# A change to a kernel

A Trainium2 kernel in Tile for eight cores. Each change is traced through the code before it is run; then its result is given, and at the end why.

## The inputs

From the reference program:

~~~python
D_MODEL = 1024
BATCH = 1
SEQ = 512
DEPTH = 1
CTX_LEN = 256
GRID_W = 64
ATTN_HEADS = 8
ATTN_KV_HEADS = 2
ATTN_GROUP = ATTN_HEADS // ATTN_KV_HEADS
HEAD_DIM = 128
ROPE_AXIS_DIM = HEAD_DIM // 2
ROPE_THETA = 10000.0
Q_BLOCK = 128
GDN_HEADS = 8
GDN_DK = 128
GDN_DV = 128
GDN_CHUNK = 64
SHORT_CONV = 3
D_FF = 2816
FFN_CONV = 3
NORM_EPS = 1e-6
ATTN_Q_W = ATTN_HEADS * HEAD_DIM
ATTN_KV_W = ATTN_KV_HEADS * HEAD_DIM
GDN_QK_W = GDN_HEADS * GDN_DK
GDN_V_W = GDN_HEADS * GDN_DV
GDN_CONV_W = 2 * GDN_QK_W + GDN_V_W
IN_SPLITS = (ATTN_KV_W, ATTN_KV_W, GDN_CONV_W, 2 * GDN_HEADS, 2 * GDN_HEADS, ATTN_Q_W, GDN_V_W, 2 * D_MODEL)
CTX_COLS = 2 * ATTN_KV_W + GDN_CONV_W + 4 * GDN_HEADS
IN_COLS = CTX_COLS + ATTN_Q_W + GDN_V_W + 2 * D_MODEL
kernel_name = 'hybrid_gqa_gdn_convffn_prefix_block'
_drawn_inputs = setup_float32
def setup_float32(seed: int = 0) -> dict:
    key = jax.random.key(0)
    ks = jax.random.split(key, 22)
    f32 = jnp.float32
    def dense(k, shape, fan_in, s=1.0):
        return s * (fan_in ** -0.5) * jax.random.normal(k, shape, f32)
    dt = jnp.exp(jax.random.uniform(ks[10], (DEPTH, 2, GDN_HEADS), f32,
                                    minval=math.log(1e-3), maxval=math.log(1e-1)))
    return {
        'x': jax.random.normal(ks[0], (BATCH, SEQ, D_MODEL), f32),
        'c': jax.random.normal(ks[1], (BATCH, D_MODEL), f32),
        'ctx': jax.random.normal(ks[2], (BATCH, CTX_LEN, D_MODEL), f32),
        'c_ctx': jax.random.normal(ks[3], (D_MODEL,), f32),
        'w_mod': dense(ks[4], (DEPTH, D_MODEL, 6 * D_MODEL), D_MODEL, 0.5),
        'b_mod': 0.02 * jax.random.normal(ks[5], (DEPTH, 6 * D_MODEL), f32),
        'w_in': dense(ks[6], (DEPTH, D_MODEL, IN_COLS), D_MODEL),
        'q_norm_w': 1.0 + 0.05 * jax.random.normal(ks[7], (DEPTH, HEAD_DIM), f32),
        'k_norm_w': 1.0 + 0.05 * jax.random.normal(ks[8], (DEPTH, HEAD_DIM), f32),
        'conv_qkv_w': dense(ks[9], (DEPTH, SHORT_CONV, GDN_CONV_W), SHORT_CONV),
        'a_log': jnp.log(jax.random.uniform(ks[11], (DEPTH, 2, GDN_HEADS), f32, minval=1.0, maxval=16.0)),
        'dt_bias': dt + jnp.log(-jnp.expm1(-dt)),
        'gdn_norm_w': 1.0 + 0.05 * jax.random.normal(ks[12], (DEPTH, GDN_DV), f32),
        'w_pa': dense(ks[13], (DEPTH, ATTN_Q_W, D_MODEL), ATTN_Q_W),
        'w_pd': dense(ks[14], (DEPTH, GDN_V_W, D_MODEL), GDN_V_W),
        'w_out': dense(ks[15], (DEPTH, D_MODEL, D_MODEL), D_MODEL),
        'w_up': dense(ks[16], (DEPTH, D_MODEL, 2 * D_FF), D_MODEL),
        'ffn_conv_w': dense(ks[17], (DEPTH, FFN_CONV, 2 * D_FF), FFN_CONV),
        'ffn_conv_b': 0.02 * jax.random.normal(ks[18], (DEPTH, 2 * D_FF), f32),
        'w_down': dense(ks[19], (DEPTH, D_FF, D_MODEL), D_FF),
        'final_norm_w': 1.0 + 0.05 * jax.random.normal(ks[20], (D_MODEL,), f32),
    }
def setup_float32(seed=0):
    import zlib
    import numpy as np
    out = dict(_drawn_inputs(seed))
    spreads = {}
    factors = {'ctx': 5.821,
     'c_ctx': 3.131,
     'b_mod': 2.933,
     'q_norm_w': 8.0,
     'k_norm_w': 8.0,
     'gdn_norm_w': 8.0,
     'ffn_conv_b': 8.0}
    for name, (base, spread) in spreads.items():
        noise = np.random.default_rng([zlib.crc32(name.encode()), seed]).standard_normal(out[name].shape)
        drawn = base * np.exp(spread * noise) if base else spread * noise
        out[name] = jnp.asarray(drawn.astype(out[name].dtype))
    for name, factor in factors.items():
        out[name] = (out[name] * factor).astype(out[name].dtype)
    return out
def setup_inputs():
    return {k: jnp.asarray(v).astype(jnp.bfloat16) for k, v in setup_float32(0).items()}
~~~

## The kernel

This version passes the check below. Parts that the changes do not touch are left out, as marked.

~~~python
import numpy as np
import ml_dtypes
import concourse.bass as bass
from concourse import mybir
BF = mybir.dt.bfloat16
F32 = mybir.dt.float32
ALU = mybir.AluOpType
ACTF = mybir.ActivationFunctionType
AX = mybir.AxisListType
GROUPS = [list(range(8))]
EPS = 1e-6
ARENA = 206 * 1024
def input_shard_spec():
    r = ("core_a", "core_b", "hbm")
    return {
        "a_log": (None, None, r),
        "dt_bias": (None, None, r),
        "w_down": (None, r, None),
    }
def _consts():
    i = np.arange(128)
    ident = np.eye(128)
# ... lines 23 to 28 left out
    for d in range(2):
        col = (i % 2) == d
        tgt = i + (1 if d == 0 else -1)
        blocks.append(ident - ((i[None, :] == tgt[:, None]) & col[:, None]))
    for d in range(2):
        for lv in range(1, 7):
            b = 1 << lv
            cols = i[((i // b) % 2) == d]
            tgt = (cols // b) + (1 if d == 0 else -1)
            blocks.append((i[:, None] == cols[None, :]).astype(np.float64) - ((i[:, None] // b) == tgt[None, :]))
    cb = np.concatenate(blocks, axis=1).astype(ml_dtypes.bfloat16)
    pair = ((i[:, None] % 64) == (i[None, :] % 64)).astype(np.float32)
# ... lines 41 to 43 left out
    cid = np.tile(np.arange(64, dtype=np.float32), rows)
# ... lines 45 to 47 left out
    C = np.stack([cos, cos], axis=2).reshape(n, 128)
    S = np.stack([-sin, sin], axis=2).reshape(n, 128)
    C = C.reshape(4, 128, 128).transpose(1, 0, 2).reshape(128, 512)
    S = S.reshape(4, 128, 128).transpose(1, 0, 2).reshape(128, 512)
    cf = np.concatenate([pair, C, S], axis=1).astype(np.float32)
    return cb, cf
class Arena:
    def __init__(self, pool, size):
        self.pool, self.size, self.used, self.peak, self.where = pool, size, [], 0, {}
    def tile(self, shape, dt, name, a, b, at=None):
        n = int(np.prod(shape[1:])) * (4 if dt == F32 else 2)
# ... lines 59 to 68 left out
        assert off + n <= self.size, (name, n, off, a, b)
        self.used.append((off, n, a, b, name))
        self.peak = max(self.peak, off + n)
        self.where[name] = off
        return self.pool.tile(list(shape), dt, name=name, offset=off)
def kernel(tc, ins, outs):
# ... lines 75 to 78 left out
    eye_d = nc.inline_tensor(np.eye(8).astype(ml_dtypes.bfloat16), name="eyeconst")
    x = ins["x"][0]
    ctx = ins["ctx"][0]
    w_in = ins["w_in"][0]
    w_mod = ins["w_mod"][0]
    w_up = ins["w_up"][0]
    out = outs[0][0]
    A = nc.scalar
    V = nc.vector
    G = nc.gpsimd
    S = nc.sync
    PE = nc.tensor
    pid = S.partition_id()
    vpid = V.partition_id()
    from contextlib import ExitStack
    with ExitStack() as es:
        sb = es.enter_context(tc.sbuf_pool(name="sb", bufs=1))
        ps = es.enter_context(tc.psum_pool(name="ps", bufs=5))
        pf = es.enter_context(tc.psum_pool(name="pf", bufs=3))
        ar = Arena(sb, ARENA)
        def T(name, shape, dt=BF, st=None, to=None, at=None):
            return ar.tile(shape, dt, name, st, st if to is None else to, at)
        NOSYNC = mybir.DependencyInfo(mybir.DependencyClass.NoSync, mybir.DependencyReason.DATA)
        phase = {"pre": None, "cur": []}
        def table(name):
            pre = A.preload_act_table_set(name)
            for i_ in phase["cur"]:
                tc.add_manual_dep(pre.ins, i_.ins.name, NOSYNC, reason="act table order")
            phase["pre"], phase["cur"] = pre, [pre]
        def act(*a, **k):
            i_ = A.activation(*a, **k)
            tc.add_manual_dep(i_.ins, phase["pre"].ins.name, NOSYNC, reason="act table order")
            phase["cur"].append(i_)
            return i_
        SILU_SET, LNEXP, EXPT = "silu_and_others", "natural_log_exp_and_others", "exp_and_others"
        epsc = {}
        def eps_col(v):
            return epsc[v][:]
        def rpow(out_, in_):
            n = in_.shape[1]
            return G.tensor_tensor(out_, in_, eps_col(-0.5)[0:in_.shape[0]].to_broadcast([in_.shape[0], n]), ALU.pow)
        def chain(*ins_):
            for a_, b_ in zip(ins_, ins_[1:]):
                tc.add_manual_dep(b_.ins, a_.ins.name, NOSYNC, reason="engine order")
        def rsqrt(out_, in_, scale, eps, st):
            src = T(f"rsq{nc.next_id()}", [128, in_.shape[1]], F32, st, st + 1)
            return V.tensor_scalar(src[:], in_, scale, eps, ALU.mult, ALU.add), rpow(out_, src[:])
        def sigmoid_tile(out_, in_, tmp):
            act(tmp, in_, ACTF.Exp, scale=-1.0)
            act(tmp, tmp, ACTF.Ln, bias=eps_col(1.0))
            act(out_, tmp, ACTF.Exp, scale=-1.0)
        def PS(shape=(128, 512), dt=F32):
            return ps.tile(list(shape), dt, name="psg", tag="psg")
        def PF(shape=(128, 512), dt=F32):
            return pf.tile(list(shape), dt, name="psf", tag="psf")
        def a2a(dst, src, stream):
            with tc.collective(replica_groups=GROUPS, shared_outs=[dst], sems=1, stream=stream) as cc:
                (rv,) = cc.sems
                inc = cc.remote_dma_broadcast_einops(dst, src, remote_sem=rv, rearrange="R p S f -> S p R f")
                cc.wait_inc(rv, inc, acquire=[dst])
        def ag(dst, src, stream):
            with tc.collective(replica_groups=GROUPS, shared_outs=[dst], sems=1, stream=stream) as cc:
                (rv,) = cc.sems
                inc = cc.remote_dma_broadcast_einops(dst, src, remote_sem=rv, repeat="R p f -> S p R f")
                cc.wait_inc(rv, inc, acquire=[dst])
        rowsc = T("rowsc", [16, 128], BF, 0)
        A.dma_start(out=rowsc[0:8, :], in_=ins["c"][0].rearrange("(a f) -> a f", f=128))
        A.dma_start(out=rowsc[8:16, :], in_=ins["c_ctx"][:].rearrange("(a f) -> a f", f=128))
        cb = T("cb", [128, 256], BF, 0, 9)
        A.dma_start(out=cb[:], in_=cb_d[:, 0:256])
        xt = [T(f"xt{i}", [128, 1024], BF, 0) for i in range(6)]
        XORD = [2, 3, 4, 5, 0, 1]
        def xload(i):
            S.dma_start(out=xt[i][:], in_=ctx[128 * i:128 * i + 128, :] if i < 2 else x[128 * i - 256:128 * i - 128, :])
        for i in XORD[:2]:
            xload(i)
        wm1 = T("wm1", [128, 8, 256], BF, 0)
        S.dma_start(out=wm1[:], in_=w_mod[:, bass.ds(pid * 256, 256)].rearrange("(k p) c -> p k c", p=128))
        rowsb = T("rowsb", [48, 128], BF, 0)
        S.dma_start(out=rowsb[:], in_=ins["b_mod"][0].rearrange("(a f) -> a f", f=128))
        rowsw = T("rowsw", [9, 128], BF, 0)
        for j in range(3):
            S.dma_start(out=rowsw[3 * j:3 * j + 3, :],
                        in_=ins["conv_qkv_w"][0][:, bass.ds(pid * 128 + 1024 * j, 128)])
        for i in XORD[2:]:
            xload(i)
        def wload(name, off, to):
            t = T(name, [128, 8, 128], BF, 0, to)
            i_ = S.dma_start(out=t[:], in_=w_in[:, bass.ds(off, 128)].rearrange("(k p) c -> p k c", p=128))
            if name != "wgk":
                held(i_)
            return t
        wgk = wload("wgk", pid * 128 + 1536, 1)
        hold = []
        def held(i_):
            if hold:
                tc.add_manual_dep(i_.ins, hold[0].ins.name, NOSYNC, reason="load order")
            else:
                hold.append(i_)
            return i_
        wdb32 = T("wdb32", [128, 8, 32], BF, 0, 1)
        held(S.dma_start(out=wdb32[:], in_=w_in[:, 3584:3616].rearrange("(k p) c -> p k c", p=128)))
        oneh = T("oneh", [128, 8], BF, 0, 1)
        held(S.dma_start(out=oneh[:], in_=eye_d[bass.ds(pid, 1), :].partition_broadcast(128)))
        al = T("al", [128, 2], BF, 0, 2)
        held(S.dma_start(out=al[:], in_=ins["a_log"][0].rearrange("a b -> (a b)").partition_broadcast(128)))
        dtb = T("dtb", [128, 2], BF, 0, 2)
        held(S.dma_start(out=dtb[:], in_=ins["dt_bias"][0].rearrange("a b -> (a b)").partition_broadcast(128)))
        wgv = wload("wgv", pid * 128 + 2560, 1)
        cm = T("cm", [128, cb_np.shape[1] - 256], BF, 0, 4)
        held(S.dma_start(out=cm[:], in_=cb_d[:, 256:cb_np.shape[1]]))
        wgq = wload("wgq", pid * 128 + 512, 4)
        wz = wload("wz", pid * 128 + 4640, 4)
        kvh = pid // 4
        waq = wload("waq", pid * 128 + 3616, 4)
        wak = wload("wak", kvh * 128, 4)
        wav = wload("wav", kvh * 128 + 256, 4)
        pairt = T("pairt", [128, 128], F32, 0, 9)
        held(S.dma_start(out=pairt[:], in_=cf_d[:, 0:128]))
        ctabt = T("ctabt", [128, 512], F32, 0, 4)
        held(S.dma_start(out=ctabt[:], in_=cf_d[:, 128:640]))
        stabt = T("stabt", [128, 512], F32, 0, 4)
        held(S.dma_start(out=stabt[:], in_=cf_d[:, 640:1152]))
        qw = T("qw", [128, 128], BF, 0, 4)
        held(S.dma_start(out=qw[:], in_=ins["q_norm_w"][0].partition_broadcast(128)))
        kw = T("kw", [128, 128], BF, 0, 4)
        held(S.dma_start(out=kw[:], in_=ins["k_norm_w"][0].partition_broadcast(128)))
        gnw = T("gnw", [128, 128], BF, 0, 4)
        held(S.dma_start(out=gnw[:], in_=ins["gdn_norm_w"][0].partition_broadcast(128)))
        xs = T("xs", [128, 512], BF, 0, 6)
        for h in range(2):
            held(S.dma_start(out=xs[64 * h:64 * h + 64, :], in_=x[bass.ds(pid * 64, 64), 512 * h:512 * h + 512]))
        wm2 = T("wm2", [128, 8, 512], BF, 0, 4)
        held(S.dma_start(out=wm2[:], in_=w_mod[:, bass.ds(pid * 512 + 2048, 512)].rearrange("(k p) c -> p k c", p=128)))
        rows2 = T("rows2", [8, 352], BF, 0, 6)
        FT = [(0, 128), (128, 128), (256, 96)]
        for gv in range(2):
            held(S.dma_start(out=rows2[4 * gv:4 * gv + 3, :], in_=ins["ffn_conv_w"][0][:, bass.ds(pid * 352 + 2816 * gv, 352)]))
            held(S.dma_start(out=rows2[4 * gv + 3:4 * gv + 4, :], in_=ins["ffn_conv_b"][0:1, bass.ds(pid * 352 + 2816 * gv, 352)]))
        fwb = T("fwb", [128, 512], BF, 0, 9)
        for h in range(2):
            held(S.dma_start(out=fwb[64 * h:64 * h + 64, :],
                        in_=ins["final_norm_w"][512 * h:512 * h + 512].partition_broadcast(64)))
        def bigload(name, src, a, b, at=None):
            t = T(name, [128, 8, 1024], BF, a, b, at)
            held(S.dma_start(out=t[:], in_=src.rearrange("(k p) c -> p k c", p=128)))
            return t
# ... lines 226 to 230 left out
        def lvmask(d, lv):
            o = 768 + (d * 6 + lv - 1) * 64
            return cm[:, o:o + 64]
# ... lines 234 to 248 left out
        def transp(out_ap, in_ap):
            PE.transpose(out_ap, in_ap, ident)
        table(LNEXP)
        c_ps = PS((128, 16), BF)
        PE.transpose(c_ps[:], rowsc[:], ident[0:16, 0:16])
        cT = T("cT", [128, 16], BF, 0, 5)
        csg = T("csg", [128, 16], F32, 0)
        sigmoid_tile(csg[:], c_ps[:], csg[:])
        cT_w = V.tensor_tensor(cT[:], csg[:], c_ps[:], ALU.mult)
        cT2 = cT[:].rearrange("p (v k) -> p v k", v=2)
        m1_ps = PF((128, 4))
        for j in range(2):
            for k in range(8):
# ... lines 262 to 265 left out
        m1a = T("m1a", [128, 8, 4], F32, 0)
        ag(m1a[:], m1s[:], "m1")
        SYNC = mybir.DependencyInfo(mybir.DependencyClass.Sync, mybir.DependencyReason.DATA)
        tc.add_manual_dep(hold[0].ins, m1s_w.ins.name, SYNC, reason="the modulation gather goes first")
        sm_ps = PF((128, 64), BF)
        PE.transpose(sm_ps[:, 0:48], rowsb[:], ident[0:48, 0:48])
        smT = T("smT", [128, 48], F32, 0, 5)
        sm_w = V.tensor_copy(smT[:], sm_ps[:, 0:48])
        cw_ps = PF((128, 16), BF)
        PE.transpose(cw_ps[:, 0:9], rowsw[:], ident[0:9, 0:9])
        cwT = T("cwT", [128, 9], F32, 0, 2)
# ... lines 277 to 285 left out
        xl_ps = [PS((128, 2, 512), BF) for _ in range(4)]
        xc_ps = [PS((128, 4, 256), BF), PF((128, 4, 256), BF)]
        vq, pq, scq = [], [], []
        for n_, i in enumerate(XORD):
            if n_ == 5:
                A.activation(sqb[:, 0:512], xt[i][:, 0:512], ACTF.Square, accum_out=ssx[:, i:i + 1])
                vq.append(V.scalar_tensor_tensor(sq[:, 0:512], xt[i][:, 512:1024], 1.0, xt[i][:, 512:1024], ALU.mult, ALU.mult, accum_out=ssh[:]))
                vq.append(V.tensor_tensor(ssx[:, i:i + 1], ssx[:, i:i + 1], ssh[:], ALU.add))
            elif n_ == 1:
                vq.insert(0, V.scalar_tensor_tensor(sq[:], xt[i][:], 1.0, xt[i][:], ALU.mult, ALU.mult, accum_out=ssx[:, i:i + 1]))
            else:
                A.activation(sqb[:], xt[i][:], ACTF.Square, accum_out=ssx[:, i:i + 1])
            v_, p_ = rsqrt(rx[:, i:i + 1], ssx[:, i:i + 1], 1.0 / 1024, EPS, 0)
            vq.append(v_)
            pq.append(p_)
            vq += scq
            if n_ == 1:
# ... lines 303 to 314 left out
        for d in range(2):
            yt_c.append(G.tensor_copy(Yt[d][:].rearrange("p l u f -> p (l u) f"), ident.unsqueeze(1).to_broadcast([128, 36, 128])))
        hT = T("hT", [128, 8, 768], BF, 0, 4)
        mod1 = T("mod1", [128, 16, 2], F32, 0)
        mod1_w = V.tensor_tensor(mod1[:], m1a[:].rearrange("p r (j v) -> p (r j) v", j=2),
# ... lines 320 to 322 left out
        for q in range(4):
            for k in (2 * q, 2 * q + 1):
                o_, i_ = hT[:, k, 256:768], xl_ps[q][:, k % 2, :]
                if q % 2 == 0:
                    V.tensor_scalar(o_, i_, mod1[:, 8 + k, 0:1], mod1[:, k, 0:1], ALU.mult, ALU.add)
                else:
                    A.activation(o_, i_, ACTF.Identity, bias=mod1[:, k, 0:1], scale=mod1[:, 8 + k, 0:1])
        for k in range(8):
            o_, i_ = hT[:, k, 0:256], xc_ps[k // 4][:, k % 4, :]
            if k < 3:
                A.activation(o_, i_, ACTF.Identity, bias=mod1[:, k, 1:2], scale=mod1[:, 8 + k, 1:2])
            else:
                ht_w = V.tensor_scalar(o_, i_, mod1[:, 8 + k, 1:2], mod1[:, k, 1:2], ALU.mult, ALU.add)
        wdb = T("wdb", [128, 8, 4], BF, 0, 1)
        wdbt = T("wdbt", [128, 8, 4, 8], BF, 0, 1)
        wdbt_w = G.tensor_tensor(wdbt[:].rearrange("p k g h -> p (k g) h"), wdb32[:].rearrange("p k (g h) -> p (k g) h", h=8),
                        oneh[:].unsqueeze(1).to_broadcast([128, 32, 8]), ALU.mult)
        with nc.allow_low_precision(reason="one-hot selection"):
            chain(ht_w, V.tensor_reduce(wdb[:], wdbt[:], AX.X, ALU.add))
        chain(*pq, wdbt_w, *yt_c)
        db_ps = PF((128, 24))
        for i in range(6):
            for k in range(8):
                PE.matmul(db_ps[:, 4 * i:4 * i + 4], hT[:, k, 128 * i:128 * i + 128], wdb[:, k, :],
                          start=(k == 0), stop=(k == 7))
        def proj_col(w, tok0, n, P=PS):
            t = P((128, n))
            for k in range(8):
                PE.matmul(t[:], w[:, k, :], hT[:, k, tok0:tok0 + n], start=(k == 0), stop=(k == 7))
            return t
        V.tensor_copy(xkl[:, 1:513], proj_col(wgk, 256, 512)[:])
# ... lines 354 to 363 left out
        for i_ in (V.tensor_copy(dtf[:], dtb[:]), V.tensor_copy(alf[:], al[:])):
            tc.add_manual_dep(i_.ins, ht_w.ins.name, NOSYNC, reason="after the modulation")
# ... lines 366 to 368 left out
        V.tensor_tensor(dan[:], dan[:], dav[:], ALU.min)
        act(sp[:], dan[:], ACTF.Exp)
        act(sp[:], sp[:], ACTF.Ln, bias=eps_col(1.0))
        V.scalar_tensor_tensor(sp[:], dav[:], 0.0, sp[:], ALU.max, ALU.add)
        act(nega[:], alf[:], ACTF.Exp)
        for d in range(2):
            V.tensor_scalar(la[:, d, :], sp[:, d, :], nega[:, d:d + 1], -1.0, ALU.mult, ALU.mult)
        lbeta = T("lbeta", [128, 2, 6], F32, 1, 2)
        act(lbeta[:], db3[:, 0:2, :], ACTF.Exp, scale=-1.0)
        act(lbeta[:], lbeta[:], ACTF.Ln, bias=eps_col(1.0))
        act(beta[:], lbeta[:], ACTF.Exp, scale=-1.0)
        HALF = [[0, 1, 2], [3, 4, 5]]
        table(EXPT)
        def conv_tok(xl, xc, j0, chunks, P=PS):
            t = P((128, len(chunks), 128))
            for n_, c in enumerate(chunks):
                src, o = (xc, c * 128) if c < 2 else (xl, (c - 2) * 128)
                for j in range(3):
                    PE.matmul(t[:, n_, :], src[:, o + j:o + j + 128], dg[:, j0 + j, :], start=(j == 0), stop=(j == 2))
            return t
        A.copy(xvl[:, 1:513], proj_col(wgv, 256, 512, PF)[:])
        A.copy(xvc[:, 1:257], proj_col(wgv, 0, 256, PF)[:])
        kraw = T("kraw", [128, 6, 128], BF, 1, 4)
        vv = T("vv", [128, 6, 128], BF, 1, 4)
# ... lines 393 to 398 left out
        def silu_conv(dst, xl, xc, j0, chunks, P=PS):
            y = conv_tok(xl, xc, j0, chunks, P)
            a, b = chunks[0], chunks[-1] + 1
            act(tnh[:, a:b, :], y[:], ACTF.Tanh)
            V.scalar_tensor_tensor(dst[:, a:b, :], tnh[:, a:b, :], 1.0, y[:], ALU.add, ALU.mult)
        for chunks in HALF:
# ... lines 405 to 420 left out
        HALF = [[0, 1, 2], [3, 4, 5]]
# ... lines 422 to 428 left out
        ecols = T("ecols", [128, 36], F32, 1, 4)
        act(ecols[:], cols[:], ACTF.Exp)
        egam = ecols[:, 0:12].rearrange("p (d c) -> p d c", d=2)
        gl = ecols[:, 12:24].rearrange("p (d c) -> p d c", d=2)
# ... lines 433 to 437 left out
        for d in range(2):
            V.tensor_tensor(lst[d][:], strict[d].unsqueeze(1).to_broadcast([128, 6, 128]),
                            la[:, d, :].unsqueeze(2).to_broadcast([128, 6, 128]), ALU.mult)
            for chunks in HALF:
                t = PS((128, 3, 128))
                a, b = chunks[0], chunks[-1] + 1
                for n_, c in enumerate(chunks):
                    PE.matmul(t[:, n_, :], lst[d][:, c, :], tri[d], start=True, stop=True)
                act(dec[d][:, a:b, :], t[:], ACTF.Exp)
                for c in chunks:
                    V.scalar_tensor_tensor(decb[d][:, c, :], dec[d][:, c, :], beta[:, d, c:c + 1], strict[1 - d], ALU.mult, ALU.mult)
        STR = [(0, 0), (1, 0), (0, 3), (1, 3)]
        def half(ap, lv, sel):
            return ap.rearrange("p (m two b) -> p m two b", two=2, b=1 << lv)[:, :, sel, :]
        def halfu(ap, lv, sel):
            return ap.rearrange("p u (m two b) -> p u m two b", two=2, b=1 << lv)[:, :, :, sel, :]
        TB = [T(f"TB{s}", [128, 2, 3, 128], BF, 2, 4) for s in range(4)]
        Tm = [TB[s][:, 0, :, :] for s in range(4)]
        TT = [TB[s][:, 1, :, :] for s in range(4)]
        def TTc(d, c):
            return TT[d + 2 * (c // 3)][:, c % 3, :]
        def both(s, lv, sc):
            ap = TB[s][:]
            b = 1 << lv
            return bass.AP(ap.tensor, ap.offset + sc * b,
                           [list(ap.ap[0]), [384 + (1 - 2 * sc) * b, 2], [2 * b, 192 // b], [1, b]])
        ATI = [T(f"ATI{s}", [128, 3, 128], BF, 2, 3) for s in range(4)]
# ... lines 465 to 472 left out
        for chunks in HALF:
            silu_conv(vv, xvl, xvc, 6, chunks, PF)
        Q = [PS((128, 2, 3, 64)) for s in range(4)]
        for lv in range(1, 7):
# ... lines 477 to 491 left out
            for s, (d, u0) in enumerate(STR):
                if lv < 6:
                    A.copy(both(s, lv, d), Q[s][:].rearrange("p w u (m b) -> p w (u m) b", b=b))
                else:
                    inv_end = A.copy(halfu(TT[s], lv, 1 - d), Q[s][:, 1, :, :].rearrange("p u (m b) -> p u m b", b=b))
        A.copy(xql[:, 1:513], proj_col(wgq, 256, 512)[:])
        for d in range(2):
            t = PS()
            for l in range(4):
                PE.matmul(t[:, 128 * l:128 * l + 128], la[:, d, 2 + l:3 + l].to_broadcast([128, 128]), tri[d],
                          start=True, stop=True)
            act(Erow[d][:], t[:], ACTF.Exp)
        qps = PS()
        for j in range(3):
            PE.matmul(qps[:], dg[:, j, :], xql[:, j:j + 512], start=(j == 0), stop=(j == 2))
        qT = T("qT", [128, 512], BF, 2, 4)
        qsg = T("qsg", [128, 512], F32, 2, 4)
        act(qsg[:], qps[:], ACTF.Tanh)
        V.scalar_tensor_tensor(qT[:], qsg[:], 1.0, qps[:], ALU.add, ALU.mult)
        rk = T("rk", [128, 6], F32, 2, 4)
# ... lines 512 to 540 left out
        for l in range(4):
            PE.matmul(t[:, l, :], khT[:, 2 + l, :], qT[:, 128 * l:128 * l + 128], start=True, stop=True)
        for d in range(2):
            V.tensor_tensor(pT[d][:].rearrange("p (l f) -> p l f", l=4), t[:], decm[d][:], ALU.mult)
        qE = [T(f"qE{d}", [128, 512], BF, 3, 4) for d in range(2)]
        for d in range(2):
            G.tensor_tensor(qE[d][:], qT[:], Erow[d][:], ALU.mult)
        UW = [T(f"UW{d}", [128, 6, 256], BF, 4) for d in range(2)]
        ORD = [[0, 1, 2, 3, 4, 5], [1, 0, 5, 4, 3, 2]]
        for pr in range(3):
            for d in range(2):
                xp = PS((128, 2, 256))
                cs = ORD[d][2 * pr:2 * pr + 2]
                for n_, c in enumerate(cs):
                    PE.matmul(xp[:, n_, 0:128], TTc(d, c), v2[:, c, :], start=True, stop=True)
                    PE.matmul(xp[:, n_, 128:256], TTc(d, c), ek[d][:, c, :], start=True, stop=True)
                for n_, c in enumerate(cs):
                    if d == 0 and pr < 2:
                        V.tensor_scalar(UW[d][:, c, :], xp[:, n_, :], brk[:, d, c:c + 1], None, ALU.mult)
                    else:
                        A.mul(UW[d][:, c, :], xp[:, n_, :], brk[:, d, c:c + 1])
        MT = [T(f"MT{d}", [128, 6, 128], BF, 4) for d in range(2)]
        st = [[None] * 6 for _ in range(2)]
        for d in range(2):
            mp = PS((128, 4, 128))
            for n_ in range(4):
                c = ORD[d][1 + n_]
                PE.matmul(mp[:, n_, :], UW[d][:, c, 128:256], kd[d][:, c, :], start=True, stop=True)
            for n_ in range(4):
                c = ORD[d][1 + n_]
                V.scalar_tensor_tensor(MT[d][:, c, :], ident, gl[:, d, c:c + 1], mp[:, n_, :], ALU.mult, ALU.subtract)
        for step in range(5):
            for d in range(2):
                c = ORD[d][step]
                sp_ = PS((128, 128))
                PE.matmul(sp_[:], kd[d][:, c, :], UW[d][:, c, 0:128], start=True, stop=(step == 0))
                if step > 0:
                    PE.matmul(sp_[:], MT[d][:, c, :], st[d][step][:], start=False, stop=True)
                s_new = T(f"st{d}_{step + 1}", [128, 128], BF, 4)
                if d == 0:
                    V.tensor_copy(s_new[:], sp_[:])
                else:
                    A.copy(s_new[:], sp_[:])
                st[d][step + 1] = s_new
        Qp = [T(f"Qp{d}", [128, 512], BF, 4) for d in range(2)]
        for d in range(2):
            qp = PS()
            for l in range(4):
                PE.matmul(qp[:, 128 * l:128 * l + 128], UW[d][:, 2 + l, 128:256], pT[d][:, 128 * l:128 * l + 128], start=True, stop=True)
            V.tensor_tensor(Qp[d][:], qE[d][:], qp[:], ALU.subtract)
        op = PS((128, 4, 128))
        for l in range(4):
            c = 2 + l
            for d in range(2):
                PE.matmul(op[:, l, :], pT[d][:, 128 * l:128 * l + 128], UW[d][:, c, 0:128], start=(d == 0), stop=False)
            for d in range(2):
                PE.matmul(op[:, l, :], Qp[d][:, 128 * l:128 * l + 128], st[d][ORD[d].index(c)][:], start=False, stop=(d == 1))
        def proj_tok(w, i, po):
            for k in range(8):
                PE.matmul(po, hT[:, k, 128 * i:128 * i + 128], w[:, k, :], start=(k == 0), stop=(k == 7))
        wgate = [bigload(f"wgate{g}", w_in[:, 5664 + 1024 * g:6688 + 1024 * g], 1, 4) for g in range(2)]
        wpa = bigload("wpa", ins["w_pa"][0], 3, 6)
        wpd = bigload("wpd", ins["w_pd"][0], 4, 6)
        fa = T("fa", [128, 4, 128], F32, 3, 5)
        fb = T("fb", [128, 4, 128], F32, 3, 5)
        fc = T("fc", [128, 4, 128], F32, 3, 5)
        flat = lambda t: t[:].rearrange("p a b -> p (a b)")
        def rms_scaled(po, n, xn, w, mul, name):
            ss = T(name + "ss", [128, n], F32, 3, 5)
            r = T(name + "r", [128, n], F32, 3, 5)
            for a in range(n):
                A.activation(sqa[:, 0:128], po[:, a, :], ACTF.Square, accum_out=ss[:, a:a + 1])
            rsqrt(r[:], ss[:], 1.0 / mul, 128 * EPS / mul, 3)
            for a in range(n):
                V.scalar_tensor_tensor(xn[:, a, :], po[:, a, :], r[:, a:a + 1], w[:], ALU.mult, ALU.mult)
        def rope(xn, a_, b_, o_):
            G.tensor_tensor(a_[:], xn[:], ctab.rearrange("p (l f) -> p l f", l=4), ALU.mult)
            for h in range(2):
                V.tensor_tensor(b_[:].rearrange("p l (a h f) -> p (l a) h f", a=2, h=2)[:, :, h, :],
                                xn[:].rearrange("p l (a h f) -> p (l a) h f", a=2, h=2)[:, :, 1 - h, :],
                                stab.rearrange("p (l a h f) -> p (l a) h f", l=4, a=2, h=2)[:, :, h, :], ALU.mult)
            V.tensor_tensor(o_[:], a_[:], b_[:], ALU.add)
        gz = T("gz", [128, 4, 128], BF, 3, 6)
        zp = PF((128, 4, 128))
        for l in range(4):
            proj_tok(wz, 2 + l, zp[:, l, :])
        act(fa[:], zp[:], ACTF.Tanh, scale=0.5)
        V.scalar_tensor_tensor(fa[:], fa[:], 1.0, zp[:], ALU.add, ALU.mult)
        G.tensor_tensor(gz[:], fa[:], gnw[:].unsqueeze(1).to_broadcast([128, 4, 128]), ALU.mult)
        av = T("av", [128, 6, 128], BF, 3, 5)
        for g in range(2):
            vp = PF((128, 3, 128))
            for n_ in range(3):
                proj_tok(wav, 3 * g + n_, vp[:, n_, :])
            A.copy(av[:, 3 * g:3 * g + 3, :], vp[:])
        qpz = PF((128, 4, 128))
        for l in range(4):
            proj_tok(waq, 2 + l, qpz[:, l, :])
        rms_scaled(qpz, 4, fb, qw, 1.0, "aq")
        qr = T("aqo", [128, 4, 128], BF, 3, 5)
        rope(fb, fa, fc, qr)
        kps = PF((128, 4, 128))
        for l in range(4):
            proj_tok(wak, 2 + l, kps[:, l, :])
        tp = PF((128, 4, 128), BF)
        for l in range(4):
            transp(tp[:, l, :], qr[:, l, :])
        aqT = T("aqT", [128, 4, 128], BF, 3, 5)
        V.tensor_copy(aqT[:], tp[:])
        kn = T("kn", [128, 4, 128], F32, 3, 5)
        rms_scaled(kps, 4, kn, kw, 128.0, "ak")
        kr = T("ako", [128, 4, 128], BF, 3, 5)
        rope(kn, fa, fc, kr)
        kcp = PF((128, 2, 128))
        for l in range(2):
            proj_tok(wak, l, kcp[:, l, :])
        akT = T("akT", [128, 6, 128], BF, 3, 5)
        tp = PF((128, 4, 128), BF)
        for l in range(4):
            transp(tp[:, l, :], kr[:, l, :])
        V.tensor_copy(akT[:, 2:6, :], tp[:])
        kcr = T("kcr", [128, 2, 128], BF, 3, 5)
        rms_scaled(kcp, 2, kcr, kw, 128.0, "akc")
        tp = PF((128, 2, 128), BF)
        for l in range(2):
            transp(tp[:, l, :], kcr[:, l, :])
        V.tensor_copy(akT[:, 0:2, :], tp[:])
        hsT = T("hsT", [128, 8, 64], BF, 3, 5)
        V.tensor_copy(hsT[:], hT[:, :, bass.ds(vpid * 64 + 256, 64)])
        def half_mm(po, lhs, w):
            for k in range(8):
                for h in range(2):
                    PE.matmul(po[64 * h:64 * h + 64, :], lhs(k), w[:, k, 512 * h:512 * h + 512], start=(k == 0), stop=(k == 7))
        gt_ = []
        for g in range(2):
            t = PF()
            half_mm(t, lambda k: hsT[:, k, :], wgate[g])
            gt = T(f"gt{g}", [128, 512], F32, 3, 6)
            act(gt[:], t[:], ACTF.Tanh, scale=0.5)
            gt_.append(gt)
        m2_ps = PF((128, 4))
        for j in range(4):
            for k in range(8):
                mm = PE.matmul(m2_ps[:, j:j + 1], wm2[:, k, 128 * j:128 * j + 128], cT[:, k:k + 1], start=(k == 0), stop=(k == 7))
                if j + k == 0:
                    tc.add_manual_dep(mm.ins, inv_end.ins.name, NOSYNC, reason="after the inversion")
        m2s = T("m2s", [128, 4], F32, 3, 5)
        m2s_w = V.tensor_copy(m2s[:], m2_ps[:])
        m2a = T("m2a", [128, 8, 4], F32, 3, 5)
        ag(m2a[:], m2s[:], "m2")
        wo = T("wo", [128, 8, 1024], BF, 5, 6, ar.where["wgate0"])
        wo_l = S.dma_start(out=wo[:], in_=ins["w_out"][0].rearrange("(k p) c -> p k c", p=128))
        tc.add_manual_dep(wo_l.ins, m2s_w.ins.name, SYNC, reason="the gather goes first")
        wup = []
        for gv in range(2):
            t = T(f"wup{gv}", [128, 8, 352], BF, 5, 7, ar.where["wgate1"] + 5632 * gv)
            S.dma_start(out=t[:], in_=w_up[:, bass.ds(pid * 352 + 2816 * gv, 352)].rearrange("(k p) c -> p k c", p=128))
            wup.append(t)
        wdn = T("wdn", [128, 3, 1024], BF, 5, 8)
        wd = ins["w_down"][0]
        S.dma_start(out=wdn[:, 0:2, :], in_=wd[0:256, :].rearrange("(k p) c -> p k c", p=128))
        S.dma_start(out=wdn[0:96, 2, :], in_=wd[256:352, :])
        mod2 = T("mod2", [128, 32], F32, 3, 8)
        V.tensor_tensor(mod2[:], m2a[:].rearrange("p r j -> p (r j)"), smT[:, 16:48], ALU.add)
        V.tensor_scalar(mod2[:, 16:24], mod2[:, 16:24], 1.0, None, ALU.add)
        modb = T("modb", [128, 8], BF, 3, 5)
        V.tensor_copy(modb[:], mod2[:, 0:8])
        gb = T("gb", [128, 1024], BF, 4, 6)
        for h in range(2):
            gbp = PF()
            for j in range(4):
                PE.matmul(gbp[:, 128 * j:128 * j + 128], modb[:, 4 * h + j:4 * h + j + 1].to_broadcast([128, 128]), ident,
                          start=True, stop=True)
            A.mul(gb[:, 512 * h:512 * h + 512], gbp[:], 0.5)
        PTt = T("PTt", [128, 6, 512], BF, 3, 5)
        akf = akT[:].rearrange("p c f -> p (c f)")
        pms = [T(f"pm{l}", [128, 768], BF, 3, 5) for l in range(2)]
        for l in range(4):
            nm2 = T(f"nm2{l}", [128, 2], F32, 3, 5)
            nm = T(f"nm{l}", [128, 1], F32, 3, 5)
            sm2 = T(f"sm2{l}", [128, 2], F32, 3, 5)
            sm = T(f"sm{l}", [128, 1], F32, 3, 5)
            pm = pms[l % 2]
            scs = []
            for g in range(2):
                sc_ = PS((128, 384))
                PE.matmul(sc_[:], aqT[:, l, :], akf[:, 384 * g:384 * g + 384], start=True, stop=True)
                V.tensor_reduce(nm2[:, g:g + 1], sc_[:], AX.X, ALU.max)
                scs.append(sc_)
            V.tensor_reduce(nm[:], nm2[:], AX.X, ALU.max, negate=True)
            for g in range(2):
                act(pm[:, 384 * g:384 * g + 384], scs[g][:], ACTF.Exp, bias=nm[:], accum_out=sm2[:, g:g + 1])
            V.tensor_reduce(sm[:], sm2[:], AX.X, ALU.add)
            V.reciprocal(sm[:], sm[:])
            V.tensor_scalar(pm[:], pm[:], sm[:], None, ALU.mult)
            tp = PF((128, 6, 128), BF)
            for c in range(6):
                transp(tp[:, c, :], pm[:, 128 * c:128 * c + 128])
            if l % 2 == 0:
                A.copy(PTt[:, :, 128 * l:128 * l + 128], tp[:])
            else:
                V.tensor_copy(PTt[:, :, 128 * l:128 * l + 128], tp[:])
        aop = PF()
        for c in range(6):
            PE.matmul(aop[:], av[:, c, :], PTt[:, c, :], start=(c == 0), stop=(c == 5))
        aoT = T("aoT", [128, 512], BF, 3, 5)
        A.copy(aoT[:], aop[:])
        aall = T("aall", [128, 8, 64], BF, 3, 6)
        a2a(aall[:], aoT[:].rearrange("p (s f) -> p s f", s=8), "att")
        for k in range(8):
            (V if k < 5 else G).tensor_tensor(wo[:, k, :], wo[:, k, :], gb[:], ALU.mult)
        def pair_rstd(src, name, stg):
            s_ = T(name + "s", [128, 1], F32, stg)
            r_ = T(name + "r", [128, 1], F32, stg)
            A.activation(sqa[:, 0:512], src, ACTF.Square, accum_out=s_[:])
            pp = PS((128, 1))
            PE.matmul(pp[:], pair, s_[:], start=True, stop=True)
            rsqrt(r_[:], pp[:], 1.0 / 1024, EPS, stg)
            return r_
        yap = PF()
        half_mm(yap, lambda k: aall[:, k, :], wpa)
        ya = T("ya", [128, 512], F32, 4, 6)
        V.scalar_tensor_tensor(ya[:], gt_[0][:], 1.0, yap[:], ALU.add, ALU.mult)
        sso = T("sso", [128, 4], F32, 5)
        fo = T("fo", [128, 4], F32, 5)
        for l in range(4):
            A.activation(sqa[:, 0:128], op[:, l, :], ACTF.Square, accum_out=sso[:, l:l + 1])
        V.tensor_tensor(fo[:], sso[:], e3[:], ALU.add)
        V.tensor_scalar(fo[:], fo[:], 4.0 / 128, None, ALU.mult)
        rpow(fo[:], fo[:])
        go = T("go", [128, 4, 128], BF, 5)
        for l in range(4):
            V.scalar_tensor_tensor(go[:, l, :], op[:, l, :], fo[:, l:l + 1], gz[:, l, :], ALU.mult, ALU.mult)
        tp = PS((128, 4, 128), BF)
        for l in range(4):
            transp(tp[:, l, :], go[:, l, :])
        goT = T("goT", [128, 512], BF, 5)
        V.tensor_copy(goT[:], tp[:].rearrange("p a b -> p (a b)"))
        gall = T("gall", [128, 8, 64], BF, 5, 6)
        a2a(gall[:], goT[:].rearrange("p (s f) -> p s f", s=8), "gdn")
        ydp = PS()
        half_mm(ydp, lambda k: gall[:, k, :], wpd)
        yd = T("yd", [128, 512], F32, 6)
        V.scalar_tensor_tensor(yd[:], gt_[1][:], 1.0, ydp[:], ALU.add, ALU.mult)
        yy = T("yy", [128, 512], BF, 6)
        V.tensor_tensor(yy[:], yd[:], ya[:], ALU.add)
        tp = PS((128, 4, 128), BF)
        for j in range(4):
            transp(tp[:, j, :], yy[:, 128 * j:128 * j + 128])
        yT = T("yT", [128, 4, 128], BF, 6)
        V.tensor_copy(yT[:], tp[:])
        wop = PS()
        for h in range(2):
            PE.matmul(wop[64 * h:64 * h + 64, :], ident[:, 64 * h:64 * h + 64], xs[:], start=True, stop=False)
        for k in range(8):
            for h in range(2):
                PE.matmul(wop[64 * h:64 * h + 64, :], yT[:, k % 4, 64 * (k // 4):64 * (k // 4) + 64],
                          wo[:, k, 512 * h:512 * h + 512], start=False, stop=(k == 7))
        r1 = pair_rstd(wop[:], "x1r", 6)
        x1n = T("x1n", [128, 512], BF, 6)
# ... lines 801 to 804 left out
        for g in range(2):
# ... lines 806 to 809 left out
            for h in range(2):
                for n_ in range(2):
# ... lines 812 to 814 left out
                    else:
                        act(h2s[:, m, :], tp[:, n_, 64 * h:64 * h + 64], ACTF.Identity, bias=mod2[:, 8 + m:9 + m], scale=mod2[:, 16 + m:17 + m])
        V.tensor_copy(x1h[:], wop[:])
        V.tensor_tensor(x1l[:], wop[:], x1h[:], ALU.subtract)
        h2 = [T(f"h2{g}", [128, 8, 256], BF, 7) for g in range(2)]
        for g in range(2):
            ag(h2[g][:], h2s[:, 4 * g:4 * g + 4, :].rearrange("p k t -> p (k t)"), f"h2{g}")
        h2v = [h2[g][:].rearrange("p r (k t) -> p k r t", k=4) for g in range(2)]
        sm2_ps = PF((128, 24), BF)
        smT2 = T("smT2", [128, 24], F32, 5, 7)
        for a, (o, n) in enumerate(FT):
# ... lines 826 to 829 left out
        for a, (o, n) in enumerate(FT):
            cv = []
            for gv in range(2):
                up = PS()
                for k in range(8):
                    PE.matmul(up[0:n, :], wup[gv][:, k, o:o + n], h2v[k // 4][:, k % 4, :, :], start=(k == 0), stop=(k == 7))
                r0 = a * 8 + gv * 4
                w_ = lambda j: smT2[0:n, r0 + j:r0 + j + 1]
                t = T(f"cv{gv}{a}", [128, 512], F32, 7)
                A.activation(t[0:n, :], up[0:n, :], ACTF.Identity, bias=w_(3), scale=w_(1))
                V.scalar_tensor_tensor(t[0:n, 1:512], up[0:n, 0:511], w_(0), t[0:n, 1:512], ALU.mult, ALU.add)
                V.scalar_tensor_tensor(t[0:n, 0:511], up[0:n, 1:512], w_(2), t[0:n, 0:511], ALU.mult, ALU.add)
                cv.append(t)
            sg = T(f"sg{a}", [128, 512], F32, 7)
            act(sg[0:n, :], cv[0][0:n, :], ACTF.Silu)
            V.tensor_tensor(actT[0:n, a, :], sg[0:n, :], cv[1][0:n, :], ALU.mult)
        dsts, dps = [], [[], []]
        msl = [[2 * pc, 2 * pc + 1, 4 + 2 * pc, 5 + 2 * pc] for pc in range(2)]
        for pc in range(2):
            for q in range(4):
                dps[pc].append(PS() if pc == 0 or q == 3 else PF())
        for a, (o, n) in enumerate(FT):
            for pc in range(2):
                for q, m in enumerate(msl[pc]):
                    PE.matmul(dps[pc][q][:], wdn[0:n, a, 128 * m:128 * m + 128], actT[0:n, a, :], start=(a == 0), stop=(a == 2))
        for pc in range(2):
            src = T(f"fs{pc}", [128, 8, 4, 64], BF, 8)
# ... lines 857 to 864 left out
            a2a(dst[:].rearrange("p r m t -> p r (m t)"), src[:].rearrange("p r m t -> p r (m t)"), f"rs{pc}")
            dsts.append(dst)
        fin = PS()
        for pc in range(2):
# ... lines 869 to 879 left out
        of = T("of", [128, 512], BF, 9)
# ... lines 881 to 883 left out
        for h in range(2):
            ag(oall[64 * h:64 * h + 64, :, :], of[64 * h:64 * h + 64, :], f"out{h}")
        for h in range(2):
            S.dma_start(out=ov[h], in_=oall[64 * h:64 * h + 64, :, :])
~~~

## The check

Each version is built for the chip and then run in the instruction-level simulator with its race detector on. The run must end, and the outputs must be finite and agree with the reference within bounds. A version can fail by a data race, a semaphore race, a deadlock, NaN or inf, wrong values, a read of memory that it has not written, or a refusal by the build. The simulator fills memory that was never written with NaN and refuses most reads of bytes that still belong to an earlier tile. Tile gives a tile its slot at its first write; tiles of one tag take their slots in the order in which the code first writes them, while other ready work may be reordered; a deadlock over slots is found when the kernel is built.

## Change 1, to the kernel above

~~~diff
--- before.py
+++ after.py
@@ -633,38 +633,6 @@
             for n_ in range(3):
                 proj_tok(wav, 3 * g + n_, vp[:, n_, :])
             A.copy(av[:, 3 * g:3 * g + 3, :], vp[:])
-        qpz = PF((128, 4, 128))
-        for l in range(4):
-            proj_tok(waq, 2 + l, qpz[:, l, :])
-        rms_scaled(qpz, 4, fb, qw, 1.0, "aq")
-        qr = T("aqo", [128, 4, 128], BF, 3, 5)
-        rope(fb, fa, fc, qr)
-        kps = PF((128, 4, 128))
-        for l in range(4):
-            proj_tok(wak, 2 + l, kps[:, l, :])
-        tp = PF((128, 4, 128), BF)
-        for l in range(4):
-            transp(tp[:, l, :], qr[:, l, :])
-        aqT = T("aqT", [128, 4, 128], BF, 3, 5)
-        V.tensor_copy(aqT[:], tp[:])
-        kn = T("kn", [128, 4, 128], F32, 3, 5)
-        rms_scaled(kps, 4, kn, kw, 128.0, "ak")
-        kr = T("ako", [128, 4, 128], BF, 3, 5)
-        rope(kn, fa, fc, kr)
-        kcp = PF((128, 2, 128))
-        for l in range(2):
-            proj_tok(wak, l, kcp[:, l, :])
-        akT = T("akT", [128, 6, 128], BF, 3, 5)
-        tp = PF((128, 4, 128), BF)
-        for l in range(4):
-            transp(tp[:, l, :], kr[:, l, :])
-        V.tensor_copy(akT[:, 2:6, :], tp[:])
-        kcr = T("kcr", [128, 2, 128], BF, 3, 5)
-        rms_scaled(kcp, 2, kcr, kw, 128.0, "akc")
-        tp = PF((128, 2, 128), BF)
-        for l in range(2):
-            transp(tp[:, l, :], kcr[:, l, :])
-        V.tensor_copy(akT[:, 0:2, :], tp[:])
         hsT = T("hsT", [128, 8, 64], BF, 3, 5)
         V.tensor_copy(hsT[:], hT[:, :, bass.ds(vpid * 64 + 256, 64)])
         def half_mm(po, lhs, w):
@@ -681,13 +649,43 @@
         m2_ps = PF((128, 4))
         for j in range(4):
             for k in range(8):
-                mm = PE.matmul(m2_ps[:, j:j + 1], wm2[:, k, 128 * j:128 * j + 128], cT[:, k:k + 1], start=(k == 0), stop=(k == 7))
-                if j + k == 0:
-                    tc.add_manual_dep(mm.ins, inv_end.ins.name, NOSYNC, reason="after the inversion")
+                PE.matmul(m2_ps[:, j:j + 1], wm2[:, k, 128 * j:128 * j + 128], cT[:, k:k + 1], start=(k == 0), stop=(k == 7))
         m2s = T("m2s", [128, 4], F32, 3, 5)
         m2s_w = V.tensor_copy(m2s[:], m2_ps[:])
         m2a = T("m2a", [128, 8, 4], F32, 3, 5)
         ag(m2a[:], m2s[:], "m2")
+        qpz = PF((128, 4, 128))
+        for l in range(4):
+            proj_tok(waq, 2 + l, qpz[:, l, :])
+        rms_scaled(qpz, 4, fb, qw, 1.0, "aq")
+        qr = T("aqo", [128, 4, 128], BF, 3, 5)
+        rope(fb, fa, fc, qr)
+        kps = PF((128, 4, 128))
+        for l in range(4):
+            proj_tok(wak, 2 + l, kps[:, l, :])
+        tp = PF((128, 4, 128), BF)
+        for l in range(4):
+            transp(tp[:, l, :], qr[:, l, :])
+        aqT = T("aqT", [128, 4, 128], BF, 3, 5)
+        V.tensor_copy(aqT[:], tp[:])
+        kn = T("kn", [128, 4, 128], F32, 3, 5)
+        rms_scaled(kps, 4, kn, kw, 128.0, "ak")
+        kr = T("ako", [128, 4, 128], BF, 3, 5)
+        rope(kn, fa, fc, kr)
+        kcp = PF((128, 2, 128))
+        for l in range(2):
+            proj_tok(wak, l, kcp[:, l, :])
+        akT = T("akT", [128, 6, 128], BF, 3, 5)
+        tp = PF((128, 4, 128), BF)
+        for l in range(4):
+            transp(tp[:, l, :], kr[:, l, :])
+        V.tensor_copy(akT[:, 2:6, :], tp[:])
+        kcr = T("kcr", [128, 2, 128], BF, 3, 5)
+        rms_scaled(kcp, 2, kcr, kw, 128.0, "akc")
+        tp = PF((128, 2, 128), BF)
+        for l in range(2):
+            transp(tp[:, l, :], kcr[:, l, :])
+        V.tensor_copy(akT[:, 0:2, :], tp[:])
         wo = T("wo", [128, 8, 1024], BF, 5, 6, ar.where["wgate0"])
         wo_l = S.dma_start(out=wo[:], in_=ins["w_out"][0].rearrange("(k p) c -> p k c", p=128))
         tc.add_manual_dep(wo_l.ins, m2s_w.ins.name, SYNC, reason="the gather goes first")
@@ -698,7 +696,7 @@
             wup.append(t)
         wdn = T("wdn", [128, 3, 1024], BF, 5, 8)
         wd = ins["w_down"][0]
-        S.dma_start(out=wdn[:, 0:2, :], in_=wd[0:256, :].rearrange("(k p) c -> p k c", p=128))
+        wdn_l = S.dma_start(out=wdn[:, 0:2, :], in_=wd[0:256, :].rearrange("(k p) c -> p k c", p=128))
         S.dma_start(out=wdn[0:96, 2, :], in_=wd[256:352, :])
         mod2 = T("mod2", [128, 32], F32, 3, 8)
         V.tensor_tensor(mod2[:], m2a[:].rearrange("p r j -> p (r j)"), smT[:, 16:48], ALU.add)
~~~

### Trace

1. The diff, hunk by hunk.
 - Hunk 1 removes the q/k block (`qpz` to `akT[:, 0:2, :]`) from its place before `hsT`. It touches tag `psf`, arena tiles `aqo`, `aqT`, `kn`, `ako`, `akT`, `kcr`, the ss/r/rsq columns, and reuses `fa`, `fb`, `fc`.
 - Hunk 2 drops the NoSync edge from the first m2 matmul to `inv_end`. It then reinserts the same q/k block after `ag(m2a[:], m2s[:], "m2")`.
 - Hunk 3 binds the first `wdn` load to `wdn_l`.

2. Is the moved block identical, and are its names bound? Its inputs `waq`, `wak`, `qw`, `kw`, `fb`, `fa`, `fc`, `rms_scaled` and `rope` are all defined above both places. Its outputs `aqT` and `akT` are first read at `akf = akT[:]...` and the score matmul, still later. `akT` is completely written: `[:, 2:6, :]` and `[:, 0:2, :]` cover six chunks. Inside the crossed region, `half_mm`, `hsT`, `gt` and `m2` read none of the moved outputs. No unwritten read arises here.

3. Slots of `psf`, three of them. The new order of first writes is zp, vp, vp, gate t0, gate t1, m2_ps, qpz, kps, tp, kcp, tp, tp, then the two gbp.
 - t0 takes zp's slot, after `V.scalar_tensor_tensor(fa[:], fa[:], 1.0, zp[:], ...)`.
 - t1 and m2_ps take the vp slots, each freed by `A.copy(av[...], vp[:])`.
 - qpz needs t0 freed, by `act(gt[:], t[:], ACTF.Tanh, scale=0.5)`.
 - kps needs t1; the first tp needs m2_ps, freed by `m2s_w`.
 - kcp needs qpz, whose readers are the squares and scaled writes into `fb`, all earlier.
 - The second tp needs kps, freed by `rms_scaled(kps, ...)`, written before kcp. The last tp needs the first tp, freed by the copy into `aqT`.
 - The first gbp needs kcp, freed by the third `rms_scaled`.
 Every release precedes its claimant and depends on nothing later, so no slot cycle exists.

4. Could the gates, now ahead of q/k, wait on a load that waits on q/k? They read `wgate0` and `wgate1`, stages 1 to 4, loaded before `wpa` and `wpd`. Those loads come behind the `hold` ordering, whose root waits on `m1s_w`, not on q/k. `wpa` (3–6) and `wpd` (4–6) may reuse only tiles ending by stages 2 and 3. The q/k inputs printed run to 4 or 5, so `wpd` does not wait on them either.

5. Does a later tile overwrite an operand of the delayed block? `hT`, `waq`, `wak`, `qw`, `kw` and the tables end at stage 4. The crossed tiles `hsT`, `gt0/1`, `m2s`, `m2a` start at 3, so lifetimes intersect and they get separate bytes. The first stage-5 tiles, `wo`, `wup`, `wdn`, remain after the block. `wo` sits on `wgate0` and `wup` at `wgate1 + 5632*gv`; each is 8·352·2 = 5632 bytes, two making 11264 of 16384. The gate matmuls precede both overlays.

6. The removed edge: can m2 run too early? It was NoSync, an order preference carrying no data. `wm2` and `cT` are real tile dependencies, and `m2_ps` cannot be first written before t1. The four column groups run one after another; each `start` clears bits across the bank, which the Trainium skill's PSUM page says leaves data intact. Columns already finished do not accumulate again, so values hold.

7. The earlier gather: `m2a` goes through `tc.collective` with `shared_outs=[dst]` and `wait_inc(..., acquire=[dst])`; `mod2` still reads it afterwards. The stream name and the sequence of collectives (m1, m2, att) stay unchanged. `wo_l` still synchronises on `m2s_w`, created earlier in the text, so that edge points backward. No cycle.

8. ScalarE and scratch reuse: `fa` is written for gz, read by GpSimd, then rewritten in `rope`; this order is kept and tracked by Tile. `sqa` likewise. Tanh and Exp stay in the EXPT phase since no `table` call is crossed. The Trainium skill notes a function missing from the active set gives garbage; the phase list still holds the gate Tanh calls.

9. Arena space: the same tiles with the same stages are requested, only in another order. The placement loop in `tile` is left out, so fragmentation cannot be summed; the moved items are at most 2 KiB each per partition.

10. `wdn_l` is an unused name; the transfer is unchanged. `inv_end` remains assigned but idle.

11. The riskiest new access is qpz taking the gate's bank, closed by the Tanh into `gt`; the remaining uncertainty is arena packing. The forecast is a pass.

Verdict before the run: it passes the check (chance of passing: 88 in 100).

### Result

The version passed the check.

## Why change 1 passed

A near version deadlocked:

~~~text
concourse.bass_interp.DeadlockException: Deadlock detected!
Tile rsq1442_1443 (needed by I-1444, InstTensorScalarPtr from kernel.py::125) is waiting for a slot of tag 'offset=896 bytes=32 bufs=1 align_bytes=32' of pool 'sb' (bufs=1); live tiles on the bytes of that tag's free slots: wdn_1340.
Tile rsq1484_1485 (needed by I-1486, InstTensorScalarPtr from kernel.py::125) is waiting for a slot of tag 'offset=928 bytes=32 bufs=1 align_bytes=32' of pool 'sb' (bufs=1); live tiles on the bytes of that tag's free slots: wdn_1340.
If tiles on the same bytes must be live at the same time, give one of them other bytes, for example with offset= or a larger ring window.
[cut]
~~~

From that version to this one:

~~~diff
--- before.py
+++ after.py
@@ -655,4 +655,36 @@
         m2a = T("m2a", [128, 8, 4], F32, 3, 5)
         ag(m2a[:], m2s[:], "m2")
+        qpz = PF((128, 4, 128))
+        for l in range(4):
+            proj_tok(waq, 2 + l, qpz[:, l, :])
+        rms_scaled(qpz, 4, fb, qw, 1.0, "aq")
+        qr = T("aqo", [128, 4, 128], BF, 3, 5)
+        rope(fb, fa, fc, qr)
+        kps = PF((128, 4, 128))
+        for l in range(4):
+            proj_tok(wak, 2 + l, kps[:, l, :])
+        tp = PF((128, 4, 128), BF)
+        for l in range(4):
+            transp(tp[:, l, :], qr[:, l, :])
+        aqT = T("aqT", [128, 4, 128], BF, 3, 5)
+        V.tensor_copy(aqT[:], tp[:])
+        kn = T("kn", [128, 4, 128], F32, 3, 5)
+        rms_scaled(kps, 4, kn, kw, 128.0, "ak")
+        kr = T("ako", [128, 4, 128], BF, 3, 5)
+        rope(kn, fa, fc, kr)
+        kcp = PF((128, 2, 128))
+        for l in range(2):
+            proj_tok(wak, l, kcp[:, l, :])
+        akT = T("akT", [128, 6, 128], BF, 3, 5)
+        tp = PF((128, 4, 128), BF)
+        for l in range(4):
+            transp(tp[:, l, :], kr[:, l, :])
+        V.tensor_copy(akT[:, 2:6, :], tp[:])
+        kcr = T("kcr", [128, 2, 128], BF, 3, 5)
+        rms_scaled(kcp, 2, kcr, kw, 128.0, "akc")
+        tp = PF((128, 2, 128), BF)
+        for l in range(2):
+            transp(tp[:, l, :], kcr[:, l, :])
+        V.tensor_copy(akT[:, 0:2, :], tp[:])
         wo = T("wo", [128, 8, 1024], BF, 5, 6, ar.where["wgate0"])
         wo_l = S.dma_start(out=wo[:], in_=ins["w_out"][0].rearrange("(k p) c -> p k c", p=128))
@@ -667,36 +699,4 @@
         wdn_l = S.dma_start(out=wdn[:, 0:2, :], in_=wd[0:256, :].rearrange("(k p) c -> p k c", p=128))
         S.dma_start(out=wdn[0:96, 2, :], in_=wd[256:352, :])
-        qpz = PF((128, 4, 128))
-        for l in range(4):
-            proj_tok(waq, 2 + l, qpz[:, l, :])
-        rms_scaled(qpz, 4, fb, qw, 1.0, "aq")
-        qr = T("aqo", [128, 4, 128], BF, 3, 5)
-        rope(fb, fa, fc, qr)
-        kps = PF((128, 4, 128))
-        for l in range(4):
-            proj_tok(wak, 2 + l, kps[:, l, :])
-        tp = PF((128, 4, 128), BF)
-        for l in range(4):
-            transp(tp[:, l, :], qr[:, l, :])
-        aqT = T("aqT", [128, 4, 128], BF, 3, 5)
-        V.tensor_copy(aqT[:], tp[:])
-        kn = T("kn", [128, 4, 128], F32, 3, 5)
-        rms_scaled(kps, 4, kn, kw, 128.0, "ak")
-        kr = T("ako", [128, 4, 128], BF, 3, 5)
-        rope(kn, fa, fc, kr)
-        kcp = PF((128, 2, 128))
-        for l in range(2):
-            proj_tok(wak, l, kcp[:, l, :])
-        akT = T("akT", [128, 6, 128], BF, 3, 5)
-        tp = PF((128, 4, 128), BF)
-        for l in range(4):
-            transp(tp[:, l, :], kr[:, l, :])
-        V.tensor_copy(akT[:, 2:6, :], tp[:])
-        kcr = T("kcr", [128, 2, 128], BF, 3, 5)
-        rms_scaled(kcp, 2, kcr, kw, 128.0, "akc")
-        tp = PF((128, 2, 128), BF)
-        for l in range(2):
-            transp(tp[:, l, :], kcr[:, l, :])
-        V.tensor_copy(akT[:, 0:2, :], tp[:])
         mod2 = T("mod2", [128, 32], F32, 3, 8)
         V.tensor_tensor(mod2[:], m2a[:].rearrange("p r j -> p (r j)"), smT[:, 16:48], ALU.add)
~~~

The easiest place to break is bytes shared across stages. `rms_scaled` calls `rsqrt(..., 3)`, whose scratch is `T(f"rsq{nc.next_id()}", ..., st, st + 1)`: stages 3 to 4. `wdn` is `T("wdn", [128, 3, 1024], BF, 5, 8)`, so the stage numbers let the arena give both the same bytes. Those numbers set only the address. The code's order of writes sets who holds the slot first.

In the near version the `wdn` loads stood before the q/k block. The message names `rsq1442_1443` and `rsq1484_1485` waiting at offsets 896 and 928, with `wdn_1340` live there; counting the ids on from `wdn_1340` through the printed code puts them at the `"ak"` and `"akc"` calls of `rms_scaled` in that block. `wdn` is released only after the down matmuls reading `wdn[0:n, a, ...]`. Those need `actT`, which leads back through `wo`'s product, `aall`, `aoT` and the scores to `akT`, which both calls feed, hence to the scratch. That closes the cycle, found while Tile built, so no program reached a chip.

Here the block stands before `wo = T("wo", ...)` and the `wdn` loads. The scratch is written by `V.tensor_scalar` and read by `rpow` first, and `wdn` waits for its release. The stated slot rule, that a tile gets its slot at its first write, fixes order only within one tag; that the code's order also decides between these tiles, which share bytes under different tags, is drawn from the message and the two runs.

The trace in hindsight. The forecast was right. Step 5 decided it, with "The first stage-5 tiles, `wo`, `wup`, `wdn`, remain after the block". It tested `wo` and `wup` against the gate weights, but not the `rsq` scratch under `wdn`, the overlay that broke the near version; it reached the right ordering without naming that risk. Steps 3 and 4 hold on recount, as do 5632, 11264 and 2 KiB. Step 9 rested on the left-out part of `tile`; the pass settles that the arena fits. The pass also settles the doubts over slot cycles in the simulator and build.

To carry over. When a block is moved past the first write of a later-stage arena tile, check every scratch it allocates inside helpers such as `rsqrt`: disjoint stage numbers permit shared bytes, so where the later tile's release depends on the scratch, as `wdn`'s does, the earlier-stage tile must also be written first in the code, or one of the two given other bytes.
